# A change to a kernel

A Trainium2 kernel in raw Bass. Each change is traced through the code before it is run; then its result is given, and at the end why.

## The inputs

From the reference program:

~~~python
D_MODEL = 2048
BATCH = 1
SEQ = 256
DEPTH = 1
HEAD_DIM = 128
N_ATTN_HEADS = 8
ATTN_WIDTH = N_ATTN_HEADS * HEAD_DIM
N_CONV_GROUPS = 8
CONV_CH = N_CONV_GROUPS * HEAD_DIM
MIX_WIDTH = ATTN_WIDTH + CONV_CH
IN_COLS = 3 * ATTN_WIDTH + 2 * CONV_CH
CONV_K = 31
MOBA_BLOCK = 256
MOBA_TOPK = 3
Q_CHUNK = 128
D_FF = -(-8 * D_MODEL // (3 * 256)) * 256
N_MOD = 6
RMS_EPS = 1e-6
LN_EPS = 1e-5
NEG_INF = -1e30
CHUNK = 64
N_META = 16
D_ATTN = D_MODEL // 2
ATTN_HEADS = D_ATTN // HEAD_DIM
POOL_WINDOWS = (2, 4, 8, 16)
N_POOL_GROUPS = len(POOL_WINDOWS)
D_POOL = D_MODEL // 2
POOL_GROUP_DIM = D_POOL // N_POOL_GROUPS
D_FF_2 = 11 * D_MODEL // 4
CONV_WIDTH = 3
Q_BLOCK = 128
EPS = 1e-6
SPLIT_SIZES = (D_ATTN, D_ATTN, D_ATTN, ATTN_HEADS, D_POOL, D_MODEL, D_MODEL)
SPLIT_IDX = tuple(int(i) for i in np.cumsum(SPLIT_SIZES)[:-1])
D_IN = sum(SPLIT_SIZES)
F_OFF = 3 * D_ATTN
_drawn_inputs = setup_inputs
def setup_inputs(seed=0):
    out = dict(first_inputs(seed))
    for name, value in second_inputs(seed + 1).items():
        if name != "x":
            out[name + "_2"] = value
    return out
def setup_inputs(seed=0):
    import zlib
    import numpy as np
    out = dict(_drawn_inputs(seed))
    spreads = {}
    factors = {'mix_pre_g': 7.378,
     'mix_post_g': 7.185,
     'conv_b': 4.908,
     'conv_ln_g': 7.377,
     'conv_ln_b': 8.0,
     'ffn_pre_g': 5.957,
     'ffn_post_g': 7.903,
     'mix_pre_g_2': 3.217,
     'mix_post_g_2': 11.642,
     'ffn_pre_g_2': 9.057,
     'ffn_conv_b_2': 21.383,
     'ffn_post_g_2': 65.15}
    for name, (base, spread) in spreads.items():
        noise = np.random.default_rng([zlib.crc32(name.encode()), seed]).standard_normal(out[name].shape)
        drawn = base * np.exp(spread * noise) if base else spread * noise
        out[name] = __import__('jax').numpy.asarray(drawn.astype(out[name].dtype))
    for name, factor in factors.items():
        out[name] = (out[name] * factor).astype(out[name].dtype)
    return out
~~~

## The kernel

This version passes the check below. Parts that the changes do not touch are left out, as marked.

~~~python
import numpy as np
import concourse.bass as bass
from concourse import mybir
from contextlib import ExitStack, contextmanager
D = 2048
KT = D // 128
SEQ, META = 256, 16
ALL = SEQ + META
LIVE0 = META - 2
LIVE = ALL - LIVE0
HD, HEADS = 128, 8
DA = HD * HEADS
# ... lines 13 to 18 left out
MODS = 6
# ... lines 20 to 22 left out
LEAD = 3
# ... lines 24 to 35 left out
TURN_ORDER = ["x", "x", "x"] + ["y", "y", "x"] + ["y", "x"] * 4 + ["y", "y"]
SUM_COLS = ((2, 128), (2, 128), (3, LIVE // 3), (2, 128))
# ... lines 38 to 63 stand in the diff
SB, ST = slice(META, ALL), slice(LIVE0, ALL)
SF = slice(META, ALL + 2)
ROW = 320
class Count:
# ... lines 68 to 74 left out
    def at(self, mult=1, add=0):
# ... lines 76 to 83 left out
    def mod(self, d):
        assert self.i is None or self.per % d == 0
        return self.c % d
    def next(self, n=1, mult=1, add=0):
        self.c += n
        return self.at(mult, add)
# ... lines 90 to 114 left out
    for c, _ in counts:
# ... lines 116 to 118 left out
def build(nc, tokens, params, conv_taps, f_bias, ada_first, ada_w, w_in, w_out, w_gate, w_up, w_down, w_in_2, w_f_2,
# ... lines 120 to 123 left out
    with ctx:
# ... lines 125 to 132 left out
        def place(name, reg, off, shape, dt=f32):
            n = 4
            for s in shape[1:]:
                n *= s
            spans = {"hhi": ("hhi", "hlo")}.get(reg, (reg,))
            assert off + n <= sum(sizes[r] for r in spans), name
            return nc.alloc_sbuf_tensor_at(name, shape, dt, offset=base + region[reg] + off, align_bytes=4)
# ... lines 140 to 144 left out
        def sem(name):
            return ctx.enter_context(nc.semaphore(name))
# ... lines 147 to 152 left out
        h_hi = [rows(f"h_hi{n}", "hhi", off, KT) for n, off in enumerate((184, 192, 192))]
# ... lines 154 to 160 stand in the diff
        y1 = rows("y1", "hhi", 128, KT, f32)
# ... lines 162 to 165 left out
        a1_hi = place("a1_hi", "r2", 192, [128, AT, SEQ], f32r)
# ... lines 167 to 178 left out
        sq_all = place("sq_all", "r2", 20480, [128, 4, SEQ])
# ... lines 180 to 218 left out
        ident = sb("ident", [128, 128])
        ones = sb("ones", [128, 128])
        eps = sb("eps", [128, 2])
        mask = sb("mask", [128, QSUM])
        rstd = sb("rstd", [128, ALL])
        rstd2 = sb("rstd2", [128, ALL])
        warm = sb("warm", [128, 1])
        spread = sb("spread", [128, 128])
        stat = sb("stat", [128, ALL])
        mod = sb("mod", [128, MODS, KT])
        cact = sb("cact", [128, KT])
        coef = sb("coef", [128, 4, KT])
# ... lines 231 to 234 left out
        bank = ctx.enter_context(nc.psum_tensor("bank", [128, 8, 512], f32))
        B_S, B_N, B_P, B_V = 4, 5, 6, 7
        adab, ccol, pscale = pcol[:, 0, 0:96], pcol[:, 0, 96:112], pcol[:, 0, 112:120]
        g_mix1, g_mixp1, g_ffn1, g_ffnp1 = (pcol[:, 1, 16 * n:16 * n + 16] for n in range(4))
# ... lines 239 to 241 left out
        N_Q, N_K, N_V, N_A, N_G = (4 * n for n in range(5))
        N_U, N_GA, N_GP = 12, 16, 24
# ... lines 244 to 247 left out
        half_used = sem("half_used")
        bank_free = [sem(f"bank_free{n}") for n in range(4)]
        c_loaded, rows_loaded = sem("c_loaded"), sem("rows_loaded")
# ... lines 251 to 257 stand in the diff
        ada_loaded = [sem(f"ada_loaded{n}") for n in range(ADA_RING)]
        ada_used, row_added = sem("ada_used"), sem("row_added")
        row_copied = sem("row_copied")
        pair_squared, pair_added = sem("pair_squared"), sem("pair_added")
        ada_sum, acc_summed = sem("ada_sum"), sem("acc_summed")
        mod_ready = sem("mod_ready")
        coef_ready, coef_first = sem("coef_ready"), sem("coef_first")
        sum_ready = sem("sum_ready")
        stat_ready = sem("stat_ready")
        root_ready = sem("root_ready")
# ... lines 268 to 276 left out
        spread_ready = sem("spread_ready")
# ... lines 278 to 324 left out
        def _(sp):
            halves = Count()
            def half(src):
                slot = halves.mod(RING)
                sp.wait_ge(lo_ready, halves.at(1, 1))
                sp.dma_start(raw[:, slot].rearrange("p t n -> p (t n)"), src).then_inc(raw_loaded[slot], 16)
# ... lines 331 to 333 left out
            def k_tiles(w, n, n_q=4, q0=0):
                for q in range(q0, q0 + n_q):
                    half(block(w, q, n))
# ... lines 337 to 340 left out
            def down_rows(w, chunk):
                for n in range(8):
# ... lines 343 to 349 stand in the diff
            for i in range(7):
                pre(i)
            opened(0, 0)
            pre(7)
# ... lines 354 to 366 stand in the diff
                    k_tiles(w_in, n)
            for j, q in W_OUT_ORDER:
                k_tiles(w_out, j, 1, q)
# ... lines 370 to 405 left out
            with loop(sp, 7, (halves, 12)) as i:
                this = sp.snap(i)
                ga = sp.snap(i + 1 + N_GA)
                gp = sp.snap(i + 1 + N_GP)
# ... lines 410 to 426 left out
        def _(gp):
# ... lines 428 to 435 left out
            gp.wait_ge(consts, 6)
# ... lines 437 to 439 left out
            def ada_load(a):
                slot, (part, kt) = ADA_SLOT[a], ADA_ROW[a]
                before = [b for b in range(a) if ADA_SLOT[b] == slot]
                if before and before[-1] in SUMMED:
                    gp.wait_ge(row_added, SUMMED.index(before[-1]) + 1)
                elif before:
                    gp.wait_ge(ada_used, TIMED.index(before[-1]) + 1)
                gp.dma_start(ada_raw[:, slot], ada_w[128 * kt:128 * kt + 128, (part - 2) * D:(part - 1) * D])\
                  .then_inc(ada_loaded[slot], 16)
            gp.memset(spread[:, :], 0.0).then_inc(spread_ready, 1)
# ... lines 450 to 456 stand in the diff
                ada_load(a)
            gp.wait_ge(spread_ready, 5)
            gp.wait_ge(mod_ready, 3)
            gp.memset(acc[:, :], 0.0).then_inc(acc_zero, 1)
            gp.wait_ge(acc_zero, 1)
            gp.wait_ge(h_ready, 3 * KT)
            gp.memset(y[:, :, SB], 0.0).then_inc(y_zero, 1)
            for a in range(3 * KT + 2, 4 * KT):
                ada_load(a)
            gp.wait_ge(quads_summed, 2)
            gp.memset(u2[:, :, 0:META], 0.0).then_inc(pads, 1)
            gp.memset(lf[0][:, 0:256], 0.0).then_inc(pads, 1)
            gp.memset(lf[1][:, 0:256], 0.0).then_inc(pads, 1)
            gp.wait_ge(rel_ready, 3)
# ... lines 471 to 487 left out
        def _(act):
            halves, done, banks = Count(), Count(RING), Banks()
            def convert():
                if halves.i is None and halves.c >= HALVES:
                    return
                slot = halves.mod(RING)
                act.wait_ge(raw_loaded[slot], halves.div(RING, 16, 16))
                act.wait_ge(half_used, halves.at(1, 1))
                act.activation(w_hi[:, slot], raw[:, slot], ACT.Copy).then_inc(hi_ready, 1)
                halves.next()
# ... lines 498 to 539 left out
            def next_h(step, squared, cols, gain):
# ... lines 541 to 553 left out
                act.activation(stat[:, 0:width], bank[:, B_N, 0:width], ACT.Copy).then_inc(quads_copied, 1)
                root(width, (quads_total, step + 1))
            def h_tile(kt, cols, shift=None):
                act.wait_ge(term_ready, terms.next())
                if shift is None:
                    act.activation(h1_hi[:, kt, :], y[:, kt, cols], ACT.Copy).then_inc(h_hi_ready, 1)
                else:
                    act.activation(h1_hi[:, kt, :], y[:, kt, cols], ACT.Identity,
# ... lines 562 to 592 stand in the diff
                    act.wait_ge(ag_up, n)
                act.activation(sigg[:, :, :], both(b), ACT.Sigmoid).then_inc(ag_sig, 1)
            units = 0
            def begin_conv(g):
                act.wait_ge(conv_step, 1)
                act.wait_ge(ag_up, 2 * g + 2)
# ... lines 599 to 601 left out
            def tap_unit(u):
                g, k = u // ACT_TAPS, u % ACT_TAPS
                j = DVE_TAPS + 1 + k
                if k == 0 and g:
                    act.wait_ge(taps_added, ACT_TAPS * g)
                if k > 2:
                    act.wait_ge(taps_added, u - 2)
                for t in range(4):
                    dst = tap_part[k % 2] if k else tap_sum
                    act.activation(dst[:, t, :], upad[:, 4 * g + t, j:j + SEQ], ACT.Copy,
                                   scale=cwt[:, 4 * g + t, j:j + 1]).then_inc(taps_ready, 1)
            def conv_units(step):
                nonlocal units
                if step in CONV_BEGIN:
                    begin_conv(CONV_BEGIN[step])
                for _ in range(CONV_UNITS[step]):
                    tap_unit(units)
                    units += 1
# ... lines 620 to 635 stand in the diff
                for dst, src in v_parts:
                    act.activation(dst, src, ACT.Copy).then_inc(v_copied, 1)
                act.wait_ge(p_masked, masked.next())
                for rows, o, w, j in tiles:
                    act.activation(sm[0:rows, o:o + w], sm[0:rows, o:o + w], ACT.Exp, bias=mx[0:rows, j:j + 1],
                                   accum_out=rs[0:rows, j:j + 1]).then_inc(p_exp, 1)
            def copy_pt(parts):
                act.wait_ge(pt_done, pts.next())
                for dst, src in parts:
                    act.activation(dst, src, ACT.Copy).then_inc(pt_copied, 1)
            def round_out(a_hi, head, width):
                act.wait_ge(o_done, outs.next())
                act.activation(a_hi[:, ds(head), 0:width], bank[:, B_P:B_P + 1, 0:width], ACT.Copy).then_inc(o_hi, 1)
# ... lines 649 to 668 left out
            def heads1(pair, last=False):
                body = 0 if pair is None else pair + 1
                for n in range(12):
# ... lines 672 to 674 left out
                    if pair is None and n == 10:
# ... lines 676 to 686 stand in the diff
                        act.activation(qkv1[:, g], both(g), ACT.Copy).then_inc(bank_free[g], 1)
# ... lines 688 to 698 left out
            for n in range(32):
# ... lines 700 to 704 left out
                if n < 2:
                    for t in range(4 * n, 4 * n + 4):
                        act.wait_ge(ln_term, t + 1)
                        act.activation(cv[:, t, :], cv[:, t, :], ACT.Silu, bias=lnb[:, t:t + 1]).then_inc(ln_silu, 1)
# ... lines 709 to 715 stand in the diff
                    act.wait_ge(mod_ready, 2)
                    act.activation(h_hi[0][:, :, ALL:ALL + 1], mod[:, 3].rearrange("p (t a) -> p t a", a=1), ACT.Copy)\
                       .then_inc(shift_hi, 1)
                if n == 31 or evicted < 7 and n == GROUP_END[evicted] + 1:
                    j, evicted = evicted, evicted + 1
                    act.wait_ge(half_used, done.at(1, GROUP_END[j] + 1))
# ... lines 722 to 776 left out
            def tap(dst, slot, i, b, t, first):
                for o in range(2):
                    ch = i * 4 + (t + o + first)
                    act.wait_ge(bank_free[b + o], banks.read)
                    act.activation(dst[:, t + o:t + o + 1, :], us[:, slot + o:slot + o + 1, 0:SEQ], ACT.Identity,
                                   scale=pcol[:, 4, ds(ch)], bias=pcol[:, 3, ds(ch)]).then_inc(tap_ready, 1)
# ... lines 783 to 972 left out
            def out_scaled(b, tile):
                for o in range(2):
                    act.activation(y2[:, ds(tile + o), ST], bank[:, b + o:b + o + 1, 0:LIVE], ACT.Copy,
                                   scale=g_mixp2[:, ds(tile + o)]).then_inc(bank_free[b + o], 1)
# ... lines 977 to 987 left out
        def _(dve):
            halves, done, banks = Count(), Count(RING), Banks()
            def convert():
                if halves.i is None and halves.c >= HALVES:
                    return
                slot = halves.mod(RING)
                dve.wait_ge(hi_ready, halves.at(1, 1))
                dve.tensor_tensor(w_lo[:, slot], raw[:, slot], fp(w_hi[:, slot]), ALU.subtract).then_inc(lo_ready, 1)
                halves.next()
            def group(n=4, converts=None):
                for _ in range(n if converts is None else converts):
                    convert()
                dve.wait_ge(half_used, done.next(n))
# ... lines 1001 to 1008 left out
            dve.memset(rs[:, :], 0.0).then_inc(half_used, RING)
            dve.memset(rstd[:, 0:1], 0.0).then_inc(bank_free[0], 1)
# ... lines 1011 to 1026 stand in the diff
                                         op0=ALU.mult, op1=ALU.mult).then_inc(term_ready, 1)
            roots, hs, ys = (Count() for _ in range(3))
            def inverse(width, dst=rstd, first=0):
                dve.wait_ge(root_ready, roots.at(1, 1))
                dve.reciprocal(dst[:, first:first + width], stat[:, 0:width]).then_inc(rstd_ready, 1)
                dve.wait_ge(rstd_ready, roots.next())
# ... lines 1033 to 1040 left out
            def h_rest(kt, cols, shift=None):
                dve.wait_ge(h_hi_ready, hs.next())
                if shift is None:
                    dve.tensor_tensor(h1_lo[:, kt, :], y[:, kt, cols], fp(h1_hi[:, kt, :]), ALU.subtract)\
                       .then_inc(h_ready, 1)
                else:
                    dve.scalar_tensor_tensor(out=h1_lo[:, kt, :], in0=y[:, kt, cols], scalar=shift[:, kt:kt + 1],
                                             in1=fp(h1_hi[:, kt, :]), op0=ALU.add, op1=ALU.subtract)\
                       .then_inc(h_ready, 1)
# ... lines 1050 to 1083 left out
            def add_pair(step, j):
                dve.wait_ge(pair_squared, 8 * step + j + 1)
                dve.wait_ge(pair_added, 8 * step + j + 1)
# ... lines 1087 to 1126 stand in the diff
                dve.wait_ge(conv_begun, 4 * g + n % 4 + 1)
                if n >= 4:
                    dve.wait_ge(conv_step, 1 + i - 3)
                dve.scalar_tensor_tensor(out=cv[:, t, :], in0=upad[:, t, j:j + SEQ], scalar=cwt[:, t, j:j + 1],
                                         in1=cv[:, t, :], op0=ALU.mult, op1=ALU.add).then_inc(conv_step, 1)
# ... lines 1132 to 1138 left out
            def conv_join(g):
                dve.wait_ge(taps_added, ACT_TAPS * g + ACT_TAPS - 1)
# ... lines 1141 to 1146 left out
            summed = 0
            def early_row(first=False):
                nonlocal summed
                a = SUMMED[summed]
                slot, kt = ADA_SLOT[a], ADA_ROW[a][1]
                dve.wait_ge(ada_loaded[slot], 16 * (a // ADA_RING + 1))
# ... lines 1153 to 1160 stand in the diff
                                                  in1=acc[:, :], op0=ALU.mult, op1=ALU.add)
                op.then_inc(row_added, 1)
                summed += 1
            def ada_row(dst, slot, kt):
                dve.wait_ge(ada_loaded[slot], slot_loads[slot].next(1, 16))
                dve.wait_ge(row_added, rows.at())
                dve.scalar_tensor_tensor(out=dst[:, :], in0=ada_raw[:, slot], scalar=cact[:, ds(kt)],
                                         in1=dst[:, :], op0=ALU.mult, op1=ALU.add).then_inc(row_added, 1)
                rows.next()
            def conv_ops(step):
                nonlocal taken
                for _ in range(CONV_OPS[step]):
                    g, n = taken // CONV_STEPS, taken % CONV_STEPS
                    last, adds = CONV_STEPS - 1, ACT_TAPS - 1
                    before, behind = n * adds // last, (n + 1) * adds // last
                    if n == last:
                        conv_join(g)
                    elif behind > before:
                        conv_add(g, before)
                    else:
                        conv_tap(g, n - before)
                    taken += 1
            def gated(b, n):
                dve.wait_ge(ag_sig, n + 1)
                dve.tensor_tensor(upad[:, 2 * n:2 * n + 2, CONV_K - 1:], both(b), sigg[:, :, :], ALU.mult)\
                   .then_inc(ag_up, 1)
            taken = 0
# ... lines 1188 to 1201 stand in the diff
                head = scored.c - 1 - HEADS
# ... lines 1203 to 1205 left out
                for o, w, src in parts:
                    dve.scalar_tensor_tensor(out=sm[0:rows, o:o + w], in0=src, scalar=SCALE, in1=bias[0:rows, o:o + w],
                                             op0=ALU.mult, op1=ALU.add).then_inc(soft, 1)
                dve.wait_ge(soft, soft_n.next(len(parts)))
# ... lines 1210 to 1213 left out
                dve.tensor_scalar(mx[0:rows, 0:n], mx[0:rows, 0:n], -1.0, None, ALU.mult).then_inc(p_masked, 1)
# ... lines 1215 to 1236 left out
            def fold(a, b):
                dve.tensor_tensor(ln_sum[:, :, :], a, b, ALU.add).then_inc(ln_added, 1)
                dve.wait_ge(ln_added, folds.next())
                dve.tensor_tensor(ln_sum[:, 0:2, :], ln_sum[:, 0:2, :], ln_sum[:, 2:4, :], ALU.add).then_inc(ln_added, 1)
                folds.next()
            for body in range(4):
                for n in range(12):
# ... lines 1244 to 1246 left out
                    if body and n not in (3, 7):
                        attend1(n, body - 1)
                    if body == 0 and n == 11:
                        dve.wait_ge(consts, 8)
                    if body == 1 and n == 2:
                        finish(2)
                        dve.wait_ge(mod_ready, 1)
# ... lines 1254 to 1262 stand in the diff
                    if body == 3 and n == 9:
                        dve.wait_ge(ln_squared, 2)
                        fold(ln_sq[:, 0], ln_sq[:, 1])
                    if body == 3 and n == 7:
                        dve.wait_ge(mu_sum, 1)
                        dve.tensor_scalar(stat[:, 0:SEQ], bank[:, B_N, 0:SEQ], 1.0 / DA, None, ALU.mult).then_inc(stat_ready, 1)
# ... lines 1269 to 1271 left out
                    if body == 3 and n == 11:
                        inverse(SEQ)
                        for t in range(AT):
                            dve.scalar_tensor_tensor(out=cv[:, t, :], in0=cv[:, t, :], scalar=lng[:, t:t + 1],
                                                     in1=rstd[:, 0:SEQ], op0=ALU.mult, op1=ALU.mult).then_inc(ln_term, 1)
# ... lines 1277 to 1627 left out
            parts, sums = Count(2 * 8), Count(2 * 8 + 1)
# ... lines 1629 to 1651 left out
            for m, (c, t) in enumerate(TURNS):
                dve.wait_ge(x_copied, m + 1)
                dve.wait_ge(y_turned, m + 1)
                part = x_t[:, t, 512 * c:512 * c + 512]
# ... lines 1656 to 1658 left out
        def _(pe):
# ... lines 1660 to 1689 left out
            def ada_products(rows, slot, kt, b):
                for g in range(4):
                    mm = pe.matmul(bank[32 * g:32 * g + 32, b, :], cact[:, kt:kt + 1].to_broadcast([128, 32]),
                                   rows[:, slot, 512 * g:512 * g + 512], start=kt == 0, stop=kt == KT - 1)
                return mm
            def ada_row(n, b):
                a = TIMED[n]
                slot = ADA_SLOT[a]
# ... lines 1698 to 1704 stand in the diff
                mm.then_inc(ada_sum, 1)
            def keep_busy(n):
                for _ in range(n):
                    pe.matmul(bank[:, B_V, :], ident[:, :], pcol[:, 3:7, :].rearrange("p a n -> p (a n)"),
# ... lines 1709 to 1733 stand in the diff
                    pe.wait_ge(h_ready, kt + 1)
                    for o in range(2):
                        wh = w_hi[:, slot, k, o * 128:o * 128 + 128]
                        wl = w_lo[:, slot, k, o * 128:o * 128 + 128]
                        dst, first, end = bank[:, b, 256 * o:256 * o + 256], kt == 0 and o == 0, kt == KT - 1
                        pe.matmul(dst, wh, h1_hi[:, kt, :], start=first, stop=False, skip_group_check=True)
                        pe.matmul(dst, wh, h1_lo[:, kt, :], start=False, stop=False, skip_group_check=True)
# ... lines 1741 to 1781 stand in the diff
                    for m, (dst, lhs, rhs) in enumerate(mats):
                        mm = pe.matmul(dst, lhs, rhs, start=m == 0, stop=m == len(mats) - 1)
                mm.then_inc(s_done, 1)
                for dst, src in v_parts:
                    mm = pe.transpose(dst, src, ident[:, :])
# ... lines 1787 to 1817 left out
            def half_one(b, x_hi, x_lo, kts, first, last, free=None):
# ... lines 1819 to 1834 left out
                mm.then_inc(half_used, 1)
                halves.next()
            def sum_rows(n):
                pe.wait_ge(row_added, n)
                for g in range(4):
                    mm = pe.matmul(bank[32 * g:32 * g + 32, 3, :], ones[:, 0:32], acc[:, 512 * g:512 * g + 512],
                                   start=False, stop=True)
                mm.then_inc(acc_summed, 1)
            for body in range(4):
# ... lines 1844 to 1856 stand in the diff
                        pe.wait_ge(mod_ready, 2)
                    if n in ADA_HEADS[body]:
                        for _ in range(ADA_HEADS_ROWS[body]):
                            ada_row(ada, 3 if body else B_N)
                            ada += 1
# ... lines 1862 to 2099 left out
def blocks(w):
    k, n = w.shape
    return np.ascontiguousarray(w.reshape(k // 512, 4, 128, n // 256, 256).transpose(0, 3, 2, 1, 4))\
        .reshape(k // 512, n // 256, 128, 1024)
# ... lines 2104 to 2111 stand in the diff
        return np.concatenate([cols, np.zeros((128, 128 - cols.shape[1]), np.float32)], axis=1)
    w_in_2, b_in_2 = a["w_in_2"], a["b_in_2"]
    f0, u0 = 3 * DA, 3 * DA + HEADS
    w_f = w_in_2[:, f0:f0 + 128].reshape(2, 8, 128, 128).transpose(0, 2, 1, 3).reshape(2, 128, 1024)
    tokens = np.concatenate([a["meta_tokens_2"], a["x"]]).reshape(ALL, KT, 128).transpose(2, 1, 0)
# ... lines 2117 to 2123 left out
    return dict(
# ... lines 2125 to 2127 left out
        w_in=blocks(a["w_in"]), w_out=blocks(a["w_out"]), w_gate=blocks(a["w_gate"]), w_up=blocks(a["w_up"]),
# ... lines 2129 to 2147 left out
~~~

## The check

Each version is built for the chip and then run in the instruction-level simulator with its race detector on. The run must end, and the outputs must be finite and agree with the reference within bounds. A version can fail by a data race, a semaphore race, a deadlock, NaN or inf, wrong values, a read of memory that it has not written, or a refusal by the build. The simulator fills memory that was never written with NaN and refuses most reads of bytes that still belong to an earlier tile. The race detector takes semaphore waits and drains, with what follows from them, as order. Queue order serves between TensorE's matmuls and transposes, except in the row-tile case below; on another engine it does not order a compute instruction's write after an earlier compute instruction's read, whatever the distance. It also counts as data races, when nothing orders them, two engines on one PSUM bank and 32-partition quadrant, reads included; two matmuls from different row tiles of one tiling mode into one bank and quadrant; and two Pool instructions in which different Q7 cores both read or both write the same 16 partitions, the cores being counted from each operand's start partition. A wait on an engine's compute instruction covers its earlier compute instructions. Most reads of SBUF or PSUM bytes last written under another tensor's name are refused, padding included.

## Change 1, to the kernel above

~~~diff
--- before.py
+++ after.py
@@ -38,26 +38,26 @@
 ADA_ROW = [(part, a) for part in range(2, 6) for a in range(KT)]
 ADA_RING = 3
 ADA_SLOT = [a % 3 for a in range(3 * KT)] + [a % 2 for a in range(KT)]
-ADA_HEADS = (range(9), (0, 6), (0, 6), (5, 7, 9, 11))
+ADA_HEADS = (range(10), (0, 3, 6, 9), (0, 3, 6, 9), (7, 10))
 ADA_HEADS_ROWS = (1, 2, 2, 1)
-ADA_HEADS_ADDED = ((), (2, 4, 8, 10), (2, 4, 8, 10), ())
-OPEN = 6
-LOAD_AFTER = {1: 1, 2: 2, 3: 3, 5: 4, 6: 5}
-USE_AFTER = {1: 0, 2: 1, 3: 2, 5: 3, 7: 4}
-ADA_OUT = (0, 2, 5, 8, 9)
-ADA_ADDED = range(9, 22, 2)
-SUMMED = [a for a in range(4 * KT) if KT < a < 2 * KT and a % 4 > 1 or a >= 3 * KT - len(ADA_ADDED)]
+OPEN = 8
+OPEN_BANK = (5, 4, 2, 3, 0, 1, 6, 7)
+KINDS = "SSCSCSCC" * 3 + "SSSSCCCC"
+NTH = [KINDS[:i].count(KINDS[i]) for i in range(len(KINDS))]
+ADA_OUT = (5, 8)
+ADA_ADDED = (2, 4, 6, 8, 10, 12, 14, 16, 18, 20, 21, 22)
+SUMMED = [a for a in range(2 * KT + 2, 3 * KT) if a not in (2 * KT + 4, 2 * KT + 6)]
 TIMED = [a for a in range(4 * KT) if a not in SUMMED]
-SUMMED_3 = sum(a < 2 * KT for a in SUMMED)
 SUMMED_4 = sum(a < 3 * KT for a in SUMMED)
-ACT_TAPS = 22
+ACT_TAPS = 20
 DVE_TAPS = CONV_K - 1 - ACT_TAPS
 CONV_STEPS = 4 * DVE_TAPS + ACT_TAPS
-CONV_OPS = (0, 0, 0, 0, 1, 1, 4, 4, 4, 3, 4, 3, 4, 4) + (3,) * 12 + (2, 1, 1, 1, 1, 1, 3, 1, 1, 1, 1, 2) * 2 + (2,) * 4 + (0,) * 8
-CONV_UNITS = (0, 0, 0, 0, 0, 2, 1, 2, 1, 2, 1, 2, 1, 2, 1, 1, 2, 1, 1, 1, 1, 2, 1, 1, 2, 1, 0, 1, 0, 0, 1,
-              1, 0, 1, 0, 1, 0, 1, 1, 0, 0, 1, 0, 1, 1, 0, 1, 0, 1, 1, 0, 1, 1, 0, 0, 0, 0, 0, 0, 0, 0, 0)
+CONV_OPS = (0, 0, 0, 0, 1, 2, 3, 3, 3, 4, 3, 4, 3, 4, 3, 4, 3, 4, 2, 2, 3, 2, 2, 4, 2, 2, 3, 2,
+            2, 4, 2, 2, 3, 2, 2, 4, 2, 2, 3, 2, 2, 4, 2, 2, 3, 3, 2, 2, 2, 0, 0, 0, 0, 0, 0, 0)
+CONV_UNITS = (0, 0, 0, 0, 0, 2, 1, 1, 1, 1, 2, 1, 1, 1, 1, 1, 1, 1, 1, 1, 1, 0, 2, 0, 0, 2, 1, 1,
+              1, 1, 0, 1, 1, 1, 1, 0, 1, 1, 1, 0, 2, 0, 1, 1, 1, 1, 0, 1, 0, 0, 0, 0, 0, 0, 0, 0)
 SOFT_STEPS = 1 + 2 + 1
-CONV_BEGIN = {4: 0, 20: 1}
+CONV_BEGIN = {4: 0, 22: 1}
 W_OUT_ORDER = [(j, 0) for j in range(3)] + [(j, q) for j in range(3) for q in (2, 3)] + [(j, 1) for j in range(3)] \
     + [(j, q) for j in range(3, 8) for q in range(4)]
 GROUP_END = [max(n for n, (g, _) in enumerate(W_OUT_ORDER) if g == j) for j in range(8)]
@@ -154,7 +154,8 @@
         h_lo = [rows(f"h_lo{n}", "hlo", off, KT) for n, off in enumerate((184, 192, 192))]
         h_whole_hi, h_whole_lo = rows("h_whole_hi", "hhi", 128, KT), rows("h_whole_lo", "hlo", 128, KT)
         ada_pre = place("ada_pre", "r3", 0, [128, 4, D])
-        rows_pre = place("rows_pre", "r2", 0, [128, 2, 512])
+        rows_pre = place("rows_pre", "r2", 0, [128, 512])
+        c_row = place("c_row", "r2", 24576, [128, D])
         y = place("y", "r1", 0, [128, KT, ALL])
         upad = place("upad", "r1", 0, [128, AT, CONV_K - 1 + SEQ])
         cv = place("cv", "r1", AT * (CONV_K - 1 + SEQ) * 4, [128, AT, SEQ])
@@ -251,7 +252,8 @@
         consts = sem("consts")
         cact_ready = sem("cact_ready")
         pre_loaded = [sem(f"pre_loaded{n}") for n in range(4)]
-        pre_used = sem("pre_used")
+        pre_used, tile_used = sem("pre_used"), sem("tile_used")
+        c_spread, c_copied = sem("c_spread"), sem("c_copied")
         pre_mod = sem("pre_mod")
         four_squared, four_added, four_summed = sem("four_squared"), sem("four_added"), sem("four_summed")
         ag_sig, ag_up = sem("ag_sig"), sem("ag_up")
@@ -343,7 +345,8 @@
                     half(block(w, chunk, n))
             sp.dma_start(pcol[:, 0, :], params[:, 0, :]).then_inc(c_loaded, 16)
             def pre(i):
-                sp.wait_ge(pre_used, i + 1)
+                if i >= 4:
+                    sp.wait_ge(pre_used if KINDS[i - 4] == "S" else tile_used, NTH[i - 4] + 1)
                 sp.dma_start(ada_pre[:, i % 4], ada_first[i]).then_inc(pre_loaded[i % 4], 16)
             def opened(q, g):
                 half(block(w_in, q, (N_A if g % 2 else N_G) + g // 2))
@@ -354,13 +357,14 @@
             for q in range(1, 4):
                 for n in range(8):
                     pre(8 * q + n)
-                    if n in LOAD_AFTER:
-                        opened(q - 1, LOAD_AFTER[n])
-                opened(q, 0)
-            for g in range(1, OPEN):
+                    if 0 < n < 7:
+                        opened(q - 1, n)
+                if q < 3:
+                    opened(q, 0)
+            for q in range(3):
+                opened(q, 7)
+            for g in range(8):
                 opened(3, g)
-            k_tiles(w_in, N_G + 3)
-            k_tiles(w_in, N_A + 3)
             with loop(sp, 4, (halves, 12)) as i:
                 nums = [sp.snap(i + n) for n in (N_Q, N_K, N_V)]
                 for n in nums:
@@ -450,7 +454,8 @@
             gp.wait_ge(spread_ready, 1)
             for g in range(4):
                 gp.memset(spread[32 * g:32 * g + 1, :], 1.0).then_inc(spread_ready, 1)
-            gp.wait_ge(ada_sum, 8)
+            gp.wait_ge(ada_sum, 4)
+            gp.wait_ge(tile_used, KT)
             for a in range(ADA_RING):
                 ada_load(a)
             for a in range(ADA_RING, 3 * KT + 2):
@@ -562,31 +567,40 @@
                                    bias=shift[:, kt:kt + 1]).then_inc(h_hi_ready, 1)
             def copy_rows(n, b):
                 act.activation(rows_sb[:, n % 2], bank[:, b, :], ACT.Copy).then_inc(row_copied, 1)
-            def copy_first(q, second):
-                act.wait_ge(pre_used, 4 + 8 * q + 4 + 4 * second)
-                act.activation(rows_pre[:, second], bank[:, B_V if second else B_P, :], ACT.Copy).then_inc(row_copied, 1)
-            def h_quarter(q):
-                act.wait_ge(pre_mod, 2 * q + 2)
-                for kt in range(4 * q, 4 * q + 4):
-                    h_tile(kt, SB, mod[:, 0])
+            def copy_first(q):
+                act.wait_ge(pre_used, 4 * q + 4)
+                act.activation(rows_pre[:, :], bank[:, B_V, :], ACT.Copy).then_inc(row_copied, 1)
+            def h_tiles(q, ks):
+                act.wait_ge(pre_mod, q + 1)
+                for k in ks:
+                    h_tile(4 * q + k, SB, mod[:, 0])
             for n in range(4):
                 act.activation(sq_four[:, n], xt[:, 4 * n:4 * n + 4, SB], ACT.Square).then_inc(four_squared, 1)
-            copy_first(0, 0)
+            for n in range(4):
+                act.wait_ge(c_spread, n + 1)
+                act.activation(c_row[:, 512 * n:512 * n + 512], bank[:, n, :], ACT.Copy).then_inc(c_copied, 1)
             root(SEQ, (four_summed, 1))
-            copy_first(0, 1)
+            copy_first(0)
+            h_tiles(0, (0, 1, 2))
             convert()
-            h_quarter(0)
-            for q in range(1, 4):
+            h_tiles(0, (3,))
+            for q in (1, 2):
+                for _ in range(4):
+                    convert()
+                copy_first(q)
                 for _ in range(2):
                     convert()
-                copy_first(q, 0)
-                for _ in range(3):
-                    convert()
-                copy_first(q, 1)
-                convert()
-                h_quarter(q)
+                h_tiles(q, (0, 1, 2))
+                convert()
+                h_tiles(q, (3,))
+            for _ in range(3):
+                convert()
+            copy_first(3)
+            for k in range(4):
+                convert()
+                h_tiles(3, (k,))
             done.next(3 * OPEN)
-            for _ in range(LEAD - 1):
+            for _ in range(LEAD + 2):
                 convert()
             def gate_sigmoid(b, n):
                 if n:
@@ -620,16 +634,9 @@
             for g in range(OPEN):
                 act.wait_ge(half_used, done.next())
                 if g % 2 == 0:
-                    gate_sigmoid(g, g // 2)
+                    gate_sigmoid(OPEN_BANK[g], g // 2)
                 convert()
                 conv_units(g)
-            for n in range(8):
-                convert()
-                if n == 4:
-                    act.wait_ge(half_used, done.next(4))
-                    gate_sigmoid(0, 3)
-                conv_units(OPEN + n)
-            done.next(4)
             vs, masked, pts, outs, inverted = (Count() for _ in range(5))
             def exps(sm, tiles, v_parts):
                 act.wait_ge(v_done, vs.next())
@@ -676,11 +683,11 @@
                         act.wait_ge(ada_used, KT)
                         copy_rows(2, B_N)
                     if last and n == 1:
-                        act.wait_ge(acc_summed, 1)
+                        act.wait_ge(ada_used, 2 * KT)
                         copy_rows(3, 3)
                     if pair is not None:
                         attend1(n, pair)
-                    conv_units(OPEN + 8 + 12 * body + n)
+                    conv_units(OPEN + 12 * body + n)
                     if n in (5, 8, 11):
                         g = n // 4 - 1 + n // 11
                         act.wait_ge(half_used, done.next(4))
@@ -709,7 +716,7 @@
                         act.wait_ge(ln_silu, t + 1)
                         act.activation(c_hi[:, t, SB], cv[:, t, :], ACT.Copy).then_inc(mix_hi, 1)
                 if n == 25:
-                    act.wait_ge(acc_summed, 2)
+                    act.wait_ge(acc_summed, 1)
                     act.wait_ge(mod_ready, 1)
                     copy_rows(4, 3)
                 if n == 12:
@@ -1011,16 +1018,15 @@
             dve.memset(rstd[:, 1:2], 0.0).then_inc(bank_free[1], 1)
             dve.memset(rstd[:, 2:3], 0.0).then_inc(bank_free[2], 1)
             dve.memset(rstd[:, 3:4], 0.0).then_inc(bank_free[3], 1)
-            dve.memset(rstd[:, 4:5], 0.0).then_inc(pre_used, 4)
             parts_done = Count()
             def finish(part, b=B_N):
                 dve.wait_ge(ada_sum, parts_done.next())
                 dve.tensor_tensor(mod[:, part], bank[:, b, 496:512], adab[:, KT * part:KT * part + KT], ALU.add)\
                    .then_inc(mod_ready, 1)
-            def finish_first(q, part, b):
+            def finish_first(q):
                 dve.wait_ge(ada_sum, parts_done.next())
-                dve.tensor_tensor(mod[:, part, 4 * q:4 * q + 4], bank[:, b, 496:500],
-                                  adab[:, KT * part + 4 * q:KT * part + 4 * q + 4], ALU.add).then_inc(pre_mod, 1)
+                dve.tensor_tensor(mod[:, 0, 4 * q:4 * q + 4], bank[:, B_V, 496:500], adab[:, 4 * q:4 * q + 4],
+                                  ALU.add).then_inc(pre_mod, 1)
             def shift_term(kt):
                 dve.scalar_tensor_tensor(out=y[:, ds(kt), SB], in0=xt[:, ds(kt), SB], scalar=coef[:, 0, ds(kt)],
                                          in1=rstd[:, 0:SEQ].rearrange("p (a n) -> p a n", a=1),
@@ -1087,40 +1093,86 @@
                 dve.tensor_tensor(sq_sum[step][:, :, :], sq_sum[step][:, :, :], sq_pair[step][:, j % 2], ALU.add)\
                    .then_inc(pair_added, 1)
             dve.wait_ge(rows_loaded, 64)
-            def scale_quarter(q):
-                finish_first(q, 1, B_P)
-                dve.wait_ge(pre_mod, 2 * q + 1)
-                dve.scalar_tensor_tensor(out=coef[:, 0, 4 * q:4 * q + 4], in0=mod[:, 1, 4 * q:4 * q + 4], scalar=1.0,
-                                         in1=g_mix1[:, 4 * q:4 * q + 4], op0=ALU.add, op1=ALU.mult).then_inc(coef_first, 1)
-                if q == 0:
-                    inverse(SEQ)
-                dve.wait_ge(coef_first, q + 1)
-                for kt in range(4 * q, 4 * q + 4):
-                    shift_term(kt)
-            def h_quarter(q):
-                finish_first(q, 0, B_V)
-                for kt in range(4 * q, 4 * q + 4):
-                    h_rest(kt, SB, mod[:, 0])
+            def scale_tile(kt):
+                i = [n for n in range(len(KINDS)) if KINDS[n] == "C"][kt]
+                dve.wait_ge(pre_loaded[i % 4], 16 * (i // 4 + 1))
+                dve.tensor_tensor_reduce(out=ada_pre[:, i % 4], in0=ada_pre[:, i % 4], in1=c_row[:, :], scale=1.0,
+                                         scalar=0.0, op0=ALU.mult, op1=ALU.add,
+                                         accum_out=mod[:, 1, kt:kt + 1]).then_inc(tile_used, 1)
+                dve.wait_ge(tile_used, kt + 1)
+                dve.tensor_scalar(coef[:, 3, kt:kt + 1], mod[:, 1, kt:kt + 1], adab[:, KT + kt:KT + kt + 1], 1.0, ALU.add, ALU.add)\
+                   .then_inc(coef_first, 1)
+                dve.wait_ge(coef_first, 2 * kt + 1)
+                dve.tensor_tensor(coef[:, 0, kt:kt + 1], coef[:, 3, kt:kt + 1], g_mix1[:, kt:kt + 1], ALU.mult)\
+                   .then_inc(coef_first, 1)
+            def y_tile(kt):
+                dve.wait_ge(coef_first, 2 * kt + 2)
+                shift_term(kt)
+            def h_low(kt):
+                h_rest(kt, SB, mod[:, 0])
             for n in range(1, 4):
                 dve.wait_ge(four_squared, n + 1)
                 if n > 1:
                     dve.wait_ge(four_added, n - 1)
                 dve.tensor_tensor(sq_all[:, :, :], sq_four[:, 0] if n == 1 else sq_all[:, :, :], sq_four[:, n], ALU.add)\
                    .then_inc(four_added, 1)
-            scale_quarter(0)
+            dve.wait_ge(c_copied, 4)
+            scale_tile(0)
+            scale_tile(1)
+            inverse(SEQ)
+            y_tile(0)
+            y_tile(1)
+            scale_tile(2)
+            y_tile(2)
+            finish_first(0)
+            for k in range(3):
+                h_low(k)
             convert()
-            h_quarter(0)
-            for q in range(1, 4):
-                for _ in range(3):
-                    convert()
-                scale_quarter(q)
-                for _ in range(3):
-                    convert()
-                h_quarter(q)
+            scale_tile(3)
+            y_tile(3)
+            h_low(3)
+            for q in (1, 2):
+                convert()
+                scale_tile(4 * q)
+                y_tile(4 * q)
+                convert()
+                convert()
+                scale_tile(4 * q + 1)
+                y_tile(4 * q + 1)
+                convert()
+                convert()
+                scale_tile(4 * q + 2)
+                y_tile(4 * q + 2)
+                convert()
+                finish_first(q)
+                scale_tile(4 * q + 3)
+                y_tile(4 * q + 3)
+                convert()
+                for k in range(4):
+                    h_low(4 * q + k)
+            for _ in range(3):
+                convert()
+            scale_tile(12)
+            y_tile(12)
+            convert()
+            finish_first(3)
+            scale_tile(13)
+            y_tile(13)
+            h_low(12)
+            convert()
+            h_low(13)
+            scale_tile(14)
+            y_tile(14)
+            convert()
+            h_low(14)
+            scale_tile(15)
+            y_tile(15)
+            convert()
+            h_low(15)
             done.next(3 * OPEN)
             dve.wait_ge(h_ready, KT)
             dve.memset(upad[:, :, 0:CONV_K - 1], 0.0).then_inc(conv_step, 1)
-            for _ in range(LEAD - 1):
+            for _ in range(LEAD + 2):
                 convert()
             def conv_tap(g, n):
                 j, t, i = 1 + n // 4, 4 * g + n % 4, 4 * DVE_TAPS * g + n
@@ -1153,8 +1205,6 @@
                 if summed:
                     dve.wait_ge(row_added, summed)
                 if first:
-                    if summed:
-                        dve.wait_ge(acc_summed, 1)
                     op = dve.tensor_scalar(acc[:, :], ada_raw[:, slot], cact[:, kt:kt + 1], None, ALU.mult)
                 else:
                     op = dve.scalar_tensor_tensor(out=acc[:, :], in0=ada_raw[:, slot], scalar=cact[:, kt:kt + 1],
@@ -1188,14 +1238,9 @@
             for g in range(OPEN):
                 dve.wait_ge(half_used, done.next())
                 if g % 2:
-                    gated(g, g // 2)
+                    gated(OPEN_BANK[g], g // 2)
                 convert()
                 conv_ops(g)
-            for n in range(8):
-                convert()
-                conv_ops(OPEN + n)
-            dve.wait_ge(half_used, done.next(8))
-            gated(1, 3)
             scored, soft_n, exped, outs = (Count() for _ in range(4))
             def softmax_max(sm, parts, tiles, rows):
                 dve.wait_ge(s_done, scored.next())
@@ -1254,9 +1299,7 @@
                         dve.tensor_tensor(coef[:, 1], mod[:, 2], g_mixp1, ALU.mult).then_inc(coef_ready, 1)
                     if body == 3 and n == 4:
                         finish(3, 3)
-                    if n in ADA_HEADS_ADDED[body]:
-                        early_row(summed == 0)
-                    conv_ops(OPEN + 8 + 12 * body + n)
+                    conv_ops(OPEN + 12 * body + n)
                     if body == 3 and n == 5:
                         dve.wait_ge(taps_added, 2 * ACT_TAPS)
                         fold(cv[:, 0:4, :], cv[:, 4:8, :])
@@ -1698,7 +1741,7 @@
                 pe.wait_ge(ada_loaded[slot], 16 * (a // ADA_RING + 1))
                 ada_products(ada_raw, slot, ADA_ROW[a][1], b).then_inc(ada_used, 1)
             def turn_rows(n, b):
-                pe.wait_ge(row_copied, n + 7)
+                pe.wait_ge(row_copied, n + 3)
                 for j in range(4):
                     mm = pe.matmul(bank[:, b, 496 + j:512:4], rows_sb[:, n % 2, 128 * j:128 * j + 128], ident[:, 0:128:32],
                                    start=True, stop=True)
@@ -1709,25 +1752,26 @@
                               start=True, stop=True)
             pe.wait_ge(consts, 5)
             pe.wait_ge(cact_ready, 1)
-            def piece(i):
-                q, second, pc = i // 8, i // 4 % 2, i % 4
+            def piece(p):
+                i, q, pc = [n for n in range(len(KINDS)) if KINDS[n] == "S"][p], p // 4, p % 4
                 pe.wait_ge(pre_loaded[i % 4], 16 * (i // 4 + 1))
                 if q and pc == 0:
-                    pe.wait_ge(pre_mod, 2 * q - 1 + second)
+                    pe.wait_ge(pre_mod, q)
                 for r in range(4):
                     kt = 4 * pc + r
-                    mm = pe.matmul(bank[32 * r:32 * r + 32, B_V if second else B_P, :],
+                    mm = pe.matmul(bank[32 * r:32 * r + 32, B_V, :],
                                    cact[:, kt:kt + 1].to_broadcast([128, 32]), ada_pre[:, i % 4, 512 * r:512 * r + 512],
                                    start=pc == 0, stop=pc == 3)
                 mm.then_inc(pre_used, 1)
-            def turn_first(q, second):
-                pe.wait_ge(row_copied, 2 * q + 1 + second)
+            def turn_first(q):
+                pe.wait_ge(row_copied, q + 1)
                 for j in range(4):
-                    mm = pe.matmul(bank[:, B_V if second else B_P, 496 + j:497 + j],
-                                   rows_pre[:, second, 128 * j:128 * j + 128], spread[:, 0:1], start=True, stop=True)
+                    mm = pe.matmul(bank[:, B_V, 496 + j:497 + j], rows_pre[:, 128 * j:128 * j + 128], spread[:, 0:1],
+                                   start=True, stop=True)
                 mm.then_inc(ada_sum, 1)
-            def opened(b, q):
+            def opened(g, q):
                 slot = halves.mod(RING)
+                b = OPEN_BANK[g]
                 pe.wait_ge(lo_ready, halves.at(1, RING + 1))
                 for k in range(4):
                     kt = 4 * q + k
@@ -1741,41 +1785,51 @@
                         mm = pe.matmul(dst, wl, h1_hi[:, kt, :], start=False, stop=end, skip_group_check=True)
                 mm.then_inc(half_used, 1)
                 halves.next()
-            for n in range(8):
+            for n in range(4):
+                for k in range(4):
+                    mm = pe.matmul(bank[:, n, 128 * k:128 * k + 128],
+                                   cact[:, 4 * n + k:4 * n + k + 1].to_broadcast([128, 128]), ident[:, :], start=True, stop=True)
+                mm.then_inc(c_spread, 1)
+            for n in range(3):
                 piece(n)
-                if n == 5:
-                    pe.wait_ge(four_added, 3)
-                    for t in range(4):
-                        mm = pe.matmul(bank[:, B_N, 0:SEQ], ones[:, :], sq_all[:, t, :], start=t == 0, stop=t == 3)
-                    mm.then_inc(four_summed, 1)
-                    pe.wait_ge(spread_ready, 5)
-                    turn_first(0, 0)
-            turn_first(0, 1)
-            for q in range(1, 4):
-                for n in range(8):
-                    piece(8 * q + n)
-                    if n in USE_AFTER:
-                        opened(USE_AFTER[n], q - 1)
-                    if n == 3:
-                        turn_first(q, 0)
-                turn_first(q, 1)
-                if q == 1:
-                    pe.wait_ge(root_ready, 1)
+            pe.wait_ge(four_added, 3)
+            for t in range(4):
+                mm = pe.matmul(bank[:, B_N, 0:SEQ], ones[:, :], sq_all[:, t, :], start=t == 0, stop=t == 3)
+            mm.then_inc(four_summed, 1)
+            piece(3)
+            pe.wait_ge(spread_ready, 5)
+            turn_first(0)
+            pe.wait_ge(root_ready, 1)
+            for q in (1, 2):
+                piece(4 * q)
+                opened(0, q - 1)
+                piece(4 * q + 1)
+                opened(1, q - 1)
+                opened(2, q - 1)
+                piece(4 * q + 2)
+                opened(3, q - 1)
+                piece(4 * q + 3)
+                opened(4, q - 1)
+                turn_first(q)
                 opened(5, q - 1)
+                opened(6, q - 1)
+            for n in range(4):
+                piece(12 + n)
+                opened(n, 2)
+            turn_first(3)
+            for g in (4, 5, 6):
+                opened(g, 2)
+            pe.wait_ge(pre_mod, 4)
+            for q in range(3):
+                opened(7, q)
+            ada = 0
             for g in range(OPEN):
-                opened(g, 3)
-            ada = 0
-            for n in range(8):
-                if n == 1:
-                    pe.wait_ge(ag_up, 3)
-                if n:
+                if g == 2:
+                    pe.wait_ge(ag_sig, 1)
+                if g >= 2:
                     ada_row(ada, B_N)
                     ada += 1
-                if n == 0:
-                    pe.wait_ge(ag_sig, 1)
-                if n == 4:
-                    pe.wait_ge(ag_up, 1)
-                opened(n // 4, n % 4)
+                opened(g, 3)
             probs_n, ptc, vtc = Count(), Count(), Count()
             def scores(tiles, v_parts):
                 for n, mats in enumerate(tiles):
@@ -1844,13 +1898,13 @@
                 v_ready = used[2]
                 for n in range(12):
                     if body == 0 and n == 0:
-                        pe.wait_ge(ag_sig, 4)
+                        pe.wait_ge(ag_sig, 3)
                     if body == 0 and n == 4:
+                        pe.wait_ge(ag_up, 3)
+                    if body == 0 and n == 8:
                         pe.wait_ge(ag_up, 4)
                     if body == 1 and n == 1:
                         turn_rows(2, B_N)
-                    if body == 3 and n == 0:
-                        sum_rows(SUMMED_3)
                     if body == 3 and n == 3:
                         turn_rows(3, 3)
                     if body == 3 and n == 5:
@@ -2104,8 +2158,9 @@
 def columns(*vectors):
     return np.concatenate([v.reshape(-1, 128) for v in vectors]).T
 def first_parts(w):
-    parts = w[:, :2 * D].reshape(4, 4, 128, 2, 4, 512)[:, :, :, ::-1]
-    return np.ascontiguousarray(parts.transpose(4, 3, 0, 2, 1, 5)).reshape(32, 128, 2048)
+    shift = w[:, :D].reshape(4, 4, 128, 4, 512).transpose(3, 0, 2, 1, 4).reshape(KT, 128, D)
+    scale = w[:, D:2 * D].T.reshape(KT, 128, D)
+    return np.stack([(shift if kind == "S" else scale)[n] for kind, n in zip(KINDS, NTH)])
 def laid_out(a):
     def part(*vectors):
         cols = columns(*vectors)
~~~

### Trace

1. Hunks in order.
- Constants: OPEN 6→8, OPEN_BANK, KINDS/NTH, new ADA_HEADS/ADA_OUT/ADA_ADDED/SUMMED, ACT_TAPS 20, conv schedules.
- Placement: `rows_pre` shrinks to [128,512]; `c_row` is added at r2+24576.
- Semaphores: `tile_used`, `c_spread`, `c_copied`.
- sp: `pre` waits by kind; the load order of the opening halves changes.
- Pool: ada loads wait for `ada_sum` 4 and `tile_used` 16.
- ACT: copies banks 0–3 to `c_row`, one shift copy per quarter, 8 opening groups, conv step offset, copy waits.
- DVE: `scale_tile` multiplies and reduces in place in `ada_pre`; `finish_first` handles shift only; `early_row` leaves the heads.
- PE: spreads c over banks 0–3, runs 16 pieces in bank 7, opens 8 groups, new bank waits, `row_copied` n+3.
- Host: `first_parts` lays out 16 shift and 16 scale pieces.

2. Host against use. KINDS has 24+8=32 letters, 16 of each kind. Shift index 4q+pc holds [128, r, 512] with input row 128(4pc+r)+p; `piece` uses `kt = 4*pc+r` and quarter q=p//4. These agree. Scale tile kt has partition p = output column 128kt+p and 2048 input rows along the free dim. The spread matmul gives out[m,n] = Σ cact[k]·ident[k,n] = cact[n], so `c_row` holds c in natural order on every partition. The row sum is the column of mod part 1, laid out as `adab[:, KT+kt]` is.

3. Space. `c_row` takes r2 24576..32768; `sq_all` ends at 20480+4096=24576, so they touch without overlap. `rows_pre` ends at 2048. The size of r2 is left out.

4. `ada_pre` ring. pre(4) waits KINDS[0]=S, `pre_used` 1. pre(6) waits KINDS[2]=C, `tile_used` 1. pre(16) waits KINDS[12]=C, nth 5, `tile_used` 6. pre(31) waits KINDS[27]=S, nth 15, `pre_used` 16. The initial `pre_used` of 4 is gone and no printed wait still includes it. The DVE op reads and writes the slot before its increment, so the next DMA is ordered.

5. Does `scale_tile` read something in flight? `accum_out` mod[:,1,kt] is read after `wait_ge(tile_used, kt+1)`. coef 3 is read after `coef_first` 2kt+1, coef 0 after 2kt+2. For kt=15 these are 31 and 32. `c_row` is read after `c_copied` 4. Both tensor inputs are fp32 in SBUF from partition 0, so no quadrant mismatch. `rstd` is ready because `inverse` waits before `y_tile(0)`.

6. PSUM in the opening. B_S,B_N,B_P,B_V = 4,5,6,7. Group 0 writes bank 5 only after `root_ready` 1, hence after ACT read the sum. Groups 2–5 write banks 2,3,0,1, which ACT read for `c_row`; PE waits `h_ready`, whose increments follow DVE's `c_copied` 4 wait. Group 7 writes bank 7 after `pre_mod` 4. piece(4), (8), (12) wait `pre_mod` 1,2,3 before overwriting bank 7. `turn_first` waits the ACT copy. `rows_pre` is rewritten only after pieces that waited `pre_mod` q, which follows the previous turn's read. In `opened` only kt=0, o=0 has start; per the Trainium skill's PSUM page it clears the whole bank's bits, so the second 256 columns overwrite on their first matmul.

7. Order of halves. sp: (q0, g0..6), (q1, g0..6), (q2, g0..6), then g7 for q0..2, then (q3, g0..7). PE: the same, 7+7+7+3+8=32. ACT converts 1+7+7+3+4=22, then LEAD+2=5 → 27. DVE converts 1+7+7+7=22, then 5 → 27. After 24 uses the lead is 3; eight more give 35 against 32, matching the passing version's 21/18 and 35/32.

8. Deadlock in quarter 1? DVE: conv 1, tile 4 (i=10), conv 2,3, tile 5 (i=12), conv 4,5. conv 5 needs ACT past `copy_first(1)`, i.e. `pre_used` 8, piece 7 (i=13). pre(13) needs `pre_used` 6 and half 4 issued; PE needs halves 0–3, already converted. `turn_first(1)` comes after half 4, also converted before `copy_first(1)`. DVE `finish_first(1)` needs only that. ACT's h tiles 4–6 need terms 5–7 and `pre_mod` 2. It moves.

9. Quarter 3. ACT and DVE both convert 15–17 first. PE pieces 12–15 are i=24–27; pre(27) needs `tile_used` 12, done in quarter 2. PE uses 14–17 need `h_ready` 12, then `turn_first(3)`. ACT then alternates converts 18–21 with h 12–15; DVE's converts 18–21 each come after the matching term (y 14 is made before convert 20). Converting 21 asks for at most 21 uses with any ring of one or more; halves 18–20 need nothing newer than h 12. No cycle.

10. Pool ada loads may reuse the r3 bytes: `tile_used` 16 covers DVE's last tile and `ada_sum` 4 covers the last piece. That closes the removed 8.

11. Banks passed to the heads. ada rows enter bank 5 at g≥2 after `ag_sig` 1, the sole reader of group 0. Body 0 n=0, bank 0 holds group 4: `ag_sig` 3. n=4, bank 1 holds group 5: `ag_up` 3. n=8: `ag_up` 4 covers group 7 and, through DVE's `ag_sig` wait, group 6. All match n//2 numbering.

12. ada counts. Part 2: 6+10=16 by body 0 n=9, ACT waits `ada_used` 16 at n=10. Part 3: 4×2+4×2=16 by body 2, so `ada_used` 32 in the last body is reachable. Part 4: rows 32,33 at n 7,10, after PE's `mod_ready` 2 wait at n=5; 36,38 by ADA_OUT; SUMMED has 14−2=12, ADA_ADDED 12. 4+12=16. Row 34@2, 35@4, 36@5, 37@6, 38@8, 39@8, 47@22: each load waits the row three before, already consumed. `acc_summed` is 1 now that the first `sum_rows` is gone. `turn_rows(2)` wants `row_copied` 5 = 4+1. The exact step of the remaining `sum_rows` is left out.

13. Conv schedule. Steps 8+48=56; CONV_OPS first row 68 plus second 52 = 120 = 2×60. CONV_UNITS 24+16=40 = 2×20. Can DVE outrun ACT into a cycle? Adds a(c)=⌊19c/59⌋ need a+1 units: step 9: 5 adds, 6 units; step 17: 14, 15; step 21: 17, 18; step 23: 19, 20. Reverse: unit 19 in step 22 needs 17 adds, met at step 21. Second group: step 30: 5, 6; 41: 14, 15; 46: 18, 19. Group 1's first tap is op 60, step 24, after begin at 22. Unit 20 at step 25 follows the join in step 24. Closed.

14. `c_spread` reads `ident` after `consts` 5. Is ident among the first five? The writers are left out; no printed line contradicts it. ACT's later writes near `c_row` follow `half_used` waits resting on `h_ready` 16, after DVE's last tile.

15. Weighing: no fault was found in counts, banks or layouts. The riskiest new accesses are the in-place reduction over `ada_pre`, closed by `pre` waiting on `tile_used`, and bank reuse 0–3, closed by `c_copied` 4 ahead of `h_ready`. Remaining risk sits in unseen lines: r2's size and ident's writer. The forecast is a pass.

Verdict before the run: it passes the check (chance of passing: 80 in 100).

### Result

The version deadlocked.

~~~text
DeadlockException: Deadlock detected!
simulate(): machine quiescent with 5 timeline(s) still parked — deadlock:
  The program has branches, so an instruction said to be still to come may never run.
  Core 0: PL is stuck at I-1552 (DMACopy, kernel.py:451): ada_used (Sem132) is 36 and must be >= 37. Everything found on this core that adds to it has run; PE I-10527 (Matmult, kernel.py:1735) is the last in program order.
  Core 0: SP is stuck at I-18752 (FusedRegOps, just before kernel.py:332): lo_ready (Sem105) is 167 and must be >= 168. DVE I-5772 (TensorTensor, kernel.py:1002) adds 1 on each pass of its loop, and DVE is stuck in that loop at I-18871; 280 more instructions would add to it.
  Core 0: PE is stuck at I-11953 (EventSemaphore, just before kernel.py:1886): lo_ready (Sem105) is 167 and must be >= 168. DVE I-5772 (TensorTensor, kernel.py:1002) adds 1 on each pass of its loop, and DVE is stuck in that loop at I-18871; 280 more instructions would add to it.
  Core 0: DVE is stuck at I-18871 (FusedRegOps, just before kernel.py:1217): ada_loaded0 (Sem129) is 272 and must be >= 288. PL I-1552 (DMACopy, kernel.py:451) would add 16, but PL is stuck at it; 6 more instructions would add to it.
  Core 0: ACT is stuck at I-2769 (RegisterAlu, just before kernel.py:501): raw_loaded3 (Sem103) is 656 and must be >= 672. SP I-504 (DMACopy, kernel.py:332) adds 16 on each pass of its loop, and SP is stuck in that loop at I-18752; 48 more instructions would add to it.
~~~

## Trying a fix

Pool waits for `ada_used` 37, which stays at 36. PE counts 6 rows in the opening, 10+8+8+2 in the heads and 2 by `ADA_OUT`: 36, exactly the TIMED rows below 48. The new `SUMMED` ends at `3 * KT`, so rows 48..63 fall into `TIMED`; the old `a >= 3 * KT - ...` had no upper bound. Row 50 shares slot 0 with row 48, and `TIMED.index(48) + 1` is 37. DVE's `ada_row` consumes such rows and raises `row_added` instead. Slot 0 holds 17 loads, 272; DVE needs row 50, the 18th, 288, and parks. `lo_ready` 167 and `raw_loaded3` 656 then stall PE, SP and ACT. The repair must classify rows 48..63 as summed; correcting the list serves every `ada_load`.

~~~diff
--- before.py
+++ after.py
@@ -47,5 +47,5 @@
 ADA_OUT = (5, 8)
 ADA_ADDED = (2, 4, 6, 8, 10, 12, 14, 16, 18, 20, 21, 22)
-SUMMED = [a for a in range(2 * KT + 2, 3 * KT) if a not in (2 * KT + 4, 2 * KT + 6)]
+SUMMED = [a for a in range(2 * KT + 2, 4 * KT) if a not in (2 * KT + 4, 2 * KT + 6)]
 TIMED = [a for a in range(4 * KT) if a not in SUMMED]
 SUMMED_4 = sum(a < 3 * KT for a in SUMMED)
~~~

Row 50 now waits for `row_added` 13: the 12 early rows and then row 48, which DVE adds before it asks for row 50. The later rows follow the same pattern. `SUMMED_4` stays 12, and the first 36 entries of `TIMED` are unchanged, so earlier waits keep their numbers. The remaining risk is a left-out use of either list's length, or a race or value fault later than this stall. A pass is more likely than not. Chance of passing: 87 in 100.

The patched version passed the check.

The run confirms that the deadlock is gone and that no second fault showed in the check; the patched version was not run on a chip. The patch cures the fault: the loads from row 50 on now wait for the consumer's own count. It adds no surplus order and gives up no part of the change. The same list feeds every `ada_load`, so no other printed line needs mending.

## Why change 1 failed

A reload of a buffer has to be ordered after the buffer's last consumer, directly or through other waits, and every count that it waits for has to be reached without the reload. Here `before[-1] in SUMMED` chooses between `row_added` and `ada_used`. Before the change the open upper end of `a >= 3 * KT - len(ADA_ADDED)` kept part 5 on DVE's side.

The rule comes from the code and the message. A chip would hang too, since the Trainium skill's page on debugging hangs lists unsatisfiable semaphore waits as a cause (not run).

The trace in hindsight. The forecast was wrong. Step 12 went wrong: "each load waits the row three before, already consumed". It followed the rows only to 47, where the new `range` ends, and took that sentence to cover every load. From row 48 the slots are `[a % 2 for a in range(KT)]`, so from row 50 on a load waits for the row two before.

`SUMMED` does more than count the accumulated rows of part 4: it also picks the semaphore for later loads, while `TIMED` spans `range(4 * KT)`. Comparing old and new membership row by row shows 48 to 63 changing sides. Setting PE's rows against the 52 entries of `TIMED` shows 16 entries that no PE row serves. The printed DVE `ada_row`, ending in `.then_inc(row_added, 1)`, points to the real consumer.

Step 15's "no fault was found in counts" falls with it. So does its "Remaining risk sits in unseen lines": the fault lay in the printed `SUMMED`, `TIMED` and `ada_load`, and the patched version passes with one bound of `SUMMED` changed.

To carry over. When a change rewrites a list that also selects which semaphore a buffer reload waits on, evaluate its membership over the whole index range, and match each side's length to the increments its consumer really makes.
